# A change to a kernel

A Trainium2 kernel in Tile. Each change is traced through the code before it is run; then its result is given, and at the end why.

## The inputs

From the reference program:

~~~python
D_MODEL = 1024
BATCH = 1
SEQ = 1024
DEPTH = 1
DEC_BATCH = 8
DEC_SEQ = 16
PAST_LEN = 256
CHUNK = 64
EPS = 1e-6
CONV_W = 4
A_WIDTH = D_MODEL // 4
B_WIDTH = D_MODEL // 2
C_WIDTH = D_MODEL - A_WIDTH - B_WIDTH
A_HEADS = 4
A_HEAD_DIM = A_WIDTH // A_HEADS
LRU_C = 8.0
B_HEAD_DIM = 64
B_HEADS = B_WIDTH // B_HEAD_DIM
B_GROUPS = 2
B_HPG = B_HEADS // B_GROUPS
B_STATE = 128
B_CONV_DIM = B_WIDTH + 2 * B_GROUPS * B_STATE
C_HEADS = 4
C_KDIM = C_WIDTH // C_HEADS
C_VDIM = C_WIDTH // C_HEADS
D_FF = ((-(-8 * D_MODEL // 3)) + 255) // 256 * 256
SPLIT_SIZES = (A_WIDTH, A_WIDTH, B_WIDTH, B_CONV_DIM, B_HEADS, C_WIDTH, C_WIDTH, C_WIDTH, C_WIDTH)
SPLIT_IDX = tuple(int(v) for v in np.cumsum(SPLIT_SIZES)[:-1])
IN_COLS = sum(SPLIT_SIZES)
kernel_name = "hymba_rglru_ssd_hgrn2_stream_step"
~~~

## The kernel

This version passes the check below. Parts that the changes do not touch are left out, as marked.

~~~python
from contextlib import ExitStack
import numpy as np
import concourse.bass as bass
import concourse.tile as tile
from concourse import mybir
from concourse import bacc as _bacc
from concourse._compat import with_exitstack
from concourse.bass_utils import run_bass_kernel_spmd
F32 = mybir.dt.float32
F32R = mybir.dt.float32r
BF16 = mybir.dt.bfloat16
U8 = mybir.dt.uint8
AF = mybir.ActivationFunctionType
ALU = mybir.AluOpType
P = 128
D = 1024
KD = 8
NCHUNK = 3
TPC = 3
CH = TPC * P
NT = NCHUNK * TPC
NTOK = NT * P
NB = 8
DS = 16
DFF = 2816
NF = DFF // P
EPS = 1e-6
NLEV = 7
CORR = [1.0, 1.0 / 3, 1.0 / 5, 1.0 / 7, 1.0 / 9, 1.0 / 11, 1.0 / 13, 1.0 / 15]
V_N1, V_N2, V_CWA, V_CBA, V_BA, V_BX, V_LAM, V_CWB, V_CBB, V_FN = 0, 8, 16, 24, 26, 28, 30, 32, 64, 72
NV = 80
M_UP, M_US, M_BONE, M_SEQ, M_HS, M_RS = 0, 128, 256, 384, 392, 394
NM = 522
POS = [3, 0, 1, 2, 4, 5, 6, 7, 8]
TCARGS = dict(schedule_with_timeline_sim=True)
MPR = 2000
SB = 6
XB = 2
FM = 3
PB = dict(a=2, b=2, c=3, d=1)
TQ = 1
SQ = 1
PRI = 3000
WV = 4
def _consts():
    i = np.arange(P)
    seq = i // DS
    up = (i[:, None] <= i[None, :]).astype(np.float32)
    same = (seq[:, None] == seq[None, :]).astype(np.float32)
    m = np.zeros((P, NM), np.float32)
    m[:, M_UP:M_UP + P] = up
    m[:, M_US:M_US + P] = up * same
    m[:, M_BONE:M_BONE + P] = same
    m[:, M_SEQ:M_SEQ + NB] = seq[:, None] == np.arange(NB)[None, :]
    m[:, M_HS:M_HS + 2] = (i // 64)[:, None] == np.arange(2)[None, :]
    m[:, M_RS:M_RS + P] = i % DS != 0
    lev = np.zeros((P, NLEV, 64), np.float32)
    for li in range(NLEV):
        h = 64 >> li
        t = i.reshape(-1, 2, h)[:, 1].reshape(-1)
        lev[:, li] = (i[:, None] // (2 * h) == t[None, :] // (2 * h)) & ((i[:, None] // h) % 2 == 0)
    return np.concatenate([np.eye(P, dtype=np.float32), np.ones((P, P), np.float32), m], 1), lev
@with_exitstack
def hybrid_step(ctx, tc, xT, xTp, vec, rows, nrow, wch, wtk0, wtk1, wout, wgate, wup, wdown,
# ... lines 65 to 67 left out
    V, S, G, T = nc.vector, nc.scalar, nc.gpsimd, nc.tensor
    dma = nc.sync.dma_start
    cp = ctx.enter_context(tc.tile_pool(name="cp", bufs=1))
    xp = ctx.enter_context(tc.tile_pool(name="xp", bufs=1))
    wp = ctx.enter_context(tc.tile_pool(name="wp", bufs=3))
    io = ctx.enter_context(tc.tile_pool(name="io", bufs=1))
    ps = ctx.enter_context(tc.tile_pool(name="ps", bufs=1, space=bass.MemoryType.PSUM))
    dp = ctx.enter_context(tc.tile_pool(name="dp", bufs=1, space=bass.MemoryType.DRAM))
    ffd = dp.tile([NF, P, NTOK], F32, tag="ffd", name="ffd")
    x1d = dp.tile([P, KD, NTOK], F32, tag="x1d", name="x1d")
    xbcd = dp.tile([NT, P, 8 * P], F32, tag="xbcd", name="xbcd")
    zd = dp.tile([NT, P, 512], F32, tag="zd", name="zd")
    vod = dp.tile([NT, P, 512], F32, tag="vod", name="vod")
    qkbd = dp.tile([NT, P, 6 * P], F32, tag="qkbd", name="qkbd")
    mixd = dp.tile([NCHUNK, P, 2, KD, CH], F32, tag="mixd", name="mixd")
    ad = dp.tile([72, P], F32, tag="acd", name="acd")
    p1 = tc.tile_pool(name="p1", bufs=1)
    cio = cp.tile([P, 2 * P], F32, name="cio")
    vc = cp.tile([P, NV], F32, name="vc")
    cst = cp.tile([P, 4], F32, name="cst")
    V.memset(cst[:, 0:1], -0.5)
    V.memset(cst[:, 1:2], 0.5)
    V.memset(cst[:, 2:3], float(np.exp(1.0)))
    ident, ones = cio[:, 0:P], cio[:, P:2 * P]
    n1 = vc[:, V_N1:V_N1 + 8]
    n2 = vc[:, V_N2:V_N2 + 8]
    fn = vc[:, V_FN:V_FN + 8]
    rstd1 = cp.tile([P, NT], F32, name="rstd1")
    rrow = cp.tile([P, NTOK], F32, name="rrow")
    def bank(tag, name, shape):
        n = int(np.prod(shape))
        t = ps.tile([P, 512], F32, tag=tag, name=name, bufs=PB[tag])
        v = t[:, 0:n]
        if len(shape) == 2:
            v = v.rearrange("p (a b) -> p a b", b=shape[1])
        elif len(shape) == 3:
            v = v.rearrange("p (a b c) -> p a b c", b=shape[1], c=shape[2])
        return v
    def mm(out, lhsT, rhs, start=True, stop=True):
        T.matmul(out, lhsT, rhs, start=start, stop=stop)
    def mm3(out, a, b, start, stop):
        (ah, al), (bh, bl) = a, b
        T.matmul(out, ah, bh, start=start, stop=False)
        T.matmul(out, ah, bl, start=False, stop=False)
        T.matmul(out, al, bh, start=False, stop=stop)
    def feed():
        return tc.high_priority(offset=PRI)
    wcount, pcount, bcount = [0], [0], [0]
    def load_w(src, n, name, spare=False):
        raw = wp.tile([P, 1056], F32, tag="wraw", name=f"wr_{name}", bufs=2)
        if spare:
            hi, lo = [pg.tile([P, 1024], F32R, tag=t, name=f"wx_{t}") for t in ("s1p", "g1")]
        else:
            hi = wp.tile([P, 1056], F32R, tag="whi", name=f"wh_{name}")
            lo = wp.tile([P, 1056], F32R, tag="wlo", name=f"wl_{name}")
        with feed():
            dma(raw[:, 0:n], src)
            S.activation(hi[:, 0:n], raw[:, 0:n], AF.Copy)
            wcount[0] += 1
            e = V if wcount[0] % WV == 0 else G
            e.tensor_tensor(lo[:, 0:n], raw[:, 0:n], hi[:, 0:n].bitcast(F32), ALU.subtract)
        return hi, lo
    def wk(w, k, n):
        return w[0][:, k * n:(k + 1) * n], w[1][:, k * n:(k + 1) * n]
    def powc(out, x, c):
        n = x.shape[1]
        G.tensor_tensor(out, x, cst[:, c:c + 1].to_broadcast([P, n]), ALU.pow)
    def rstd_from(out, ss, n):
        V.tensor_scalar(out, ss, 1.0 / n, EPS, ALU.mult, ALU.add)
        powc(out, out, 0)
    def split(dst_hi, dst_lo, src, eng):
        S.activation(dst_hi, src, AF.Copy)
        eng.tensor_tensor(dst_lo, src, dst_hi.bitcast(F32), ALU.subtract)
    pr = p1.__enter__()
    cm = pr.tile([P, NM], F32, name="cm")
    lev = pr.tile([P, NLEV, 64], U8, name="lev")
    rw = pr.tile([P, 24], F32, name="rw")
    nwr = pr.tile([P, 768], F32, name="nwr")
    wbd = pr.tile([P, 4, P], F32, name="wbd")
# ... lines 147 to 150 left out
    def load_cm():
        if "cm" not in st:
            st["cm"] = dma(cio, cmat[:, 0:2 * P])
    def row_scale(rs, sq, c, name):
        load_cm()
        pc = bank("d", f"pss{name}", [TPC])
        for i in range(TPC):
            for j, x in enumerate(sq):
                mm(pc[:, i:i + 1], x[:, i * P:(i + 1) * P], ones[:, 0:1], j == 0, j == len(sq) - 1)
        rstd_from(rs, pc, D)
        dg = io.tile([P, CH], F32, tag="tq", name=f"dg{name}", bufs=TQ)
        for i in range(TPC):
            V.tensor_scalar(dg[:, i * P:(i + 1) * P], ident, rs[:, i:i + 1], None, ALU.mult)
        pb = bank("d", f"prr{name}", [CH])
        mm(pb, ones, dg)
        V.tensor_copy(rrow[:, c * CH:(c + 1) * CH], pb)
    def add_sq(sq, x, k, name, eng):
        if k == 0:
            S.activation(sq, x, AF.Square)
        else:
            tq = io.tile([P, CH], F32, tag="tq", name=f"tq{name}_{k}", bufs=TQ)
            S.activation(tq, x, AF.Square)
            eng.tensor_tensor(sq, sq, tq, ALU.add)
    def slot(c, name, dt=F32R):
        return xp.tile([P, 2, KD, CH], dt, tag=f"hT{c}", name=name)
    def norm1(c):
        hT = slot(c, f"hT{c}")
        st["hT", c] = hT
        xg = []
        for k in range(0, KD, 3):
            n = min(3, KD - k)
            x = pr.tile([P, 3, CH], F32, tag="S", name=f"xk{c}_{k}", bufs=SB)
            dma(x[:, 0:n, :], xT[c, :, k * CH:(k + n) * CH].rearrange("p (k s) -> p k s", s=CH))
            xg.append(x[:, 0:n, :])
            for j in range(n):
                w = n1[:, k + j:k + j + 1]
                S.activation(hT[:, 0, k + j, :], x[:, j, :], AF.Copy, scale=w)
                V.scalar_tensor_tensor(hT[:, 1, k + j, :], x[:, j, :], w, hT[:, 0, k + j, :].bitcast(F32),
                                       ALU.mult, ALU.subtract)
        for g, x in enumerate(xg):
            S.activation(x, x, AF.Square)
            if g:
                sq = xg[0][:, 0:x.shape[1], :]
                (V if c == 0 else G).tensor_tensor(sq, sq, x, ALU.add)
        row_scale(rstd1[:, c * TPC:(c + 1) * TPC], [xg[0][:, j, :] for j in range(3)], c, f"1{c}")
    def ch_tile(m, name):
        w = st.pop(("w", name), None) or load_w(wch[m], 1024, name)
        for c in range(NCHUNK):
            hT = st["hT", c]
            tg = "a"
            if name[0] in "fq":
                tg = "aabbccc"[pcount[0] % 7]
                pcount[0] += 1
            pm = bank(tg, f"pm{name}_{c}", [CH])
            for k in range(KD):
                mm3(pm, wk(w, k, P), (hT[:, 0, k, :], hT[:, 1, k, :]), k == 0, k == KD - 1)
            yield c, pm
    def tok_piece(w, n, name, ts=range(NT)):
        for t in ts:
            hT, i = st["hT", t // TPC], t % TPC
            pm = bank("a", f"pt{name}_{t}", [n])
            for k in range(KD):
                mm3(pm, (hT[:, 0, k, i * P:(i + 1) * P], hT[:, 1, k, i * P:(i + 1) * P]),
                    wk(w[k // 4], k % 4, n), k == 0, k == KD - 1)
            yield t, pm
    def stile(name, dt=F32):
        return pr.tile([P, NTOK], dt, tag="S", name=name, bufs=SB)
    def plain_tile(m, name):
        out = stile(name)
        for c, pm in ch_tile(m, name):
            cs = slice(c * CH, (c + 1) * CH)
            with feed():
                V.tensor_tensor(out[:, cs], pm, rrow[:, cs], ALU.mult)
        return out
    def conv_tile(m, q, cw, cb, name):
        out = stile(name)
        raw = pr.tile([P, NB * 19 + 3 + 1024], F32, tag="raw", name=f"raw{name}")
        rs = raw[:, 0:NB * 19].rearrange("p (b s) -> p b s", s=19)
        rp = raw[:, NB * 19:]
        G.tensor_copy(rs[:, :, 0:3], cvs[:, q])
        G.memset(rp[:, 0:3], 0.0)
        for c, pm in ch_tile(m, name):
# ... lines 233 to 249 left out
    def mix_a(j):
# ... lines 251 to 253 left out
        t1, t2 = stile(f"a1_{j}"), stile(f"a2_{j}")
# ... lines 255 to 260 left out
        t4, t3 = stile(f"a4_{j}"), stile(f"a3_{j}")
        S.activation(t4, t1, AF.Exp, bias=sp2[:, 2 + j:3 + j], scale=sp2[:, 2 + j:3 + j])
        S.activation(t1, t1, AF.Tanh, bias=sp2[:, j:j + 1], scale=sp2[:, j:j + 1])
# ... lines 264 to 271 left out
        sm = pr.tile([P, NB], F32, tag="sm", name=f"sm{j}")
# ... lines 273 to 285 left out
        S.activation(t4, t4, AF.Tanh, scale=float(np.sqrt(2.0 / np.pi)))
# ... lines 287 to 290 left out
        for hl, v in enumerate((yh, yl)):
            for p, t, n in ((0, 1, 3), (3, 0, 1), (4, 4, 2), (6, 6, 3)):
                dma(mixd[p // TPC, :, hl, j, p % TPC * P:(p % TPC + n) * P], v[:, t * P:(t + n) * P].bitcast(F32))
    def to_tiles(dst, src):
        dma(dst.rearrange("t p s -> p t s"), src.rearrange("p (t s) -> p t s", s=P))
    def proj_f(j):
        f = plain_tile(14 + j, f"f{j}")
        ct, bc = stile(f"ct{j}"), stile(f"bc{j}")
        S.activation(ct, f, AF.Tanh, scale=0.5)
        S.activation(ct, ct, AF.Abs)
        S.activation(ct, ct, AF.Ln, bias=cst[:, 1:2], scale=0.5)
# ... lines 302 to 309 left out
    def proj_q(j):
        q = plain_tile(12 + j, f"q{j}")
        S.activation(q, q, AF.Silu)
        to_tiles(qkbd[:, :, j * P:(j + 1) * P], q)
    def proj_vdt():
        w = [load_w(wtk0[h], 1056, f"t0{h}") for h in range(2)]
        for t, pm in tok_piece(w, 264, "v"):
            r = rstd1[:, t:t + 1]
            sg = pr.tile([P, 256], F32, tag="stg", name=f"vs{t}", bufs=2)
            with feed():
                V.scalar_tensor_tensor(dtr[:, t * 8:t * 8 + 8], pm[:, 0:8], r, dtb, ALU.mult, ALU.add)
                S.activation(sg, pm[:, 8:264], AF.Copy, scale=r)
                dma(vod[t, :, 0:256], sg)
    def proj_gate(w, name, dst, ts=range(NT)):
        for t, pm in tok_piece(w, 256, name, ts):
            sg = pr.tile([P, 256], F32, tag="stg", name=f"gs{name}{t}", bufs=2)
            th = pr.tile([P, 256], F32, tag="th", name=f"th{name}{t}", bufs=2)
            with feed():
                S.activation(sg, pm, AF.Copy, scale=rstd1[:, t:t + 1])
                S.activation(th, sg, AF.Tanh, scale=0.5)
                V.scalar_tensor_tensor(sg, th, 1.0, sg, ALU.add, ALU.mult)
                dma(dst[t], sg)
    def proj_og():
        w = [load_w(wtk1[2, h], 1024, f"t3{h}") for h in range(2)]
        proj_gate(w, "og", vod[:, :, 256:512])
    def proj_z():
        for c in range(NCHUNK):
            for g in range(2):
                w = [load_w(wtk1[g, h], 1024, f"t1{g}{h}{c}") for h in range(2)]
                proj_gate(w, f"z{g}", zd[:, :, g * 256:g * 256 + 256], range(c * TPC, (c + 1) * TPC))
    def proj_xbc():
        for m in range(8):
            x = conv_tile(4 + m, 2 + m, [vc[:, V_CWB + j * 8 + m:V_CWB + j * 8 + m + 1] for j in range(4)],
                          vc[:, V_CBB + m:V_CBB + m + 1], f"b{m}")
            with feed():
                S.activation(x, x, AF.Silu)
            to_tiles(xbcd[:, :, m * P:(m + 1) * P], x)
    def halves(ap, m):
        v = ap.rearrange("p j (b two m) -> p (j b) two m", two=2, m=m)
        return v[:, :, 0, :], v[:, :, 1, :]
    def mix_c(t):
        samp, first = t == 0, t == 1
        qkb = pr.tile([P, 6, P], F32, tag="ld1", name=f"qkb{t}", bufs=2)
        dma(qkb.rearrange("p a s -> p (a s)"), qkbd[t])
        vo = pr.tile([P, 512], F32, tag="ld2", name=f"vo{t}", bufs=2)
# ... lines 355 to 358 left out
        l0 = 3 if samp else 0
        for lg in range(l0, NLEV, 2):
            ls = range(lg, min(lg + 2, NLEV))
            W = pr.tile([P, 2, 2, P], F32, tag="W", name=f"W{t}_{lg}", bufs=2)
# ... lines 363 to 370 left out
            Q = qbd[(lg // 2) % 2]
# ... lines 372 to 387 left out
        qe = pr.tile([P, 2, P], F32, tag="qe", name=f"qe{t}")
        ke = pr.tile([P, 2, P], F32, tag="ke", name=f"ke{t}")
        G.tensor_tensor(qe, q, kk, ALU.mult)
        pd = bank("b", f"pd{t}", [4])
        for j in range(2):
            mm(pd[:, j * 2:j * 2 + 2], qe[:, j, :], hsel)
        d0 = pr.tile([P, 4], F32, tag="d0", name=f"d0{t}")
# ... lines 395 to 397 left out
        ebl = pr.tile([P, 2, nb], F32, tag="ebl", name=f"ebl{t}")
        bv = bt.rearrange("p j (b s) -> p (j b) s", s=w)
# ... lines 400 to 405 left out
        qx = pr.tile([P, 2, P], F32, tag="qx", name=f"qx{t}")
# ... lines 407 to 411 left out
        kt = pr.tile([P, 256], F32, tag="kt", name=f"kt{t}")
        S.activation(kt, pk.rearrange("p a b -> p (a b)"), AF.Copy)
        po = [bank("c", f"po{t}_{r}", [2, 64]) for r in range(2)]
        if samp:
            sc0 = pr.tile([P, 2, NB, 64], F32, tag="S", name="sc0", bufs=SB)
# ... lines 417 to 430 left out
        if samp:
            V.tensor_tensor(sc0.rearrange("p j b v -> p (j b) v"), sc0.rearrange("p j b v -> p (j b) v"),
                            ebl.rearrange("p j b -> p (j b)").unsqueeze(2).to_broadcast([P, 16, 64]), ALU.mult)
            for j in range(2):
                pn = bank("c", f"pnc{j}", [NB, 64])
                for hh in range(2):
                    h = 2 * j + hh
                    for b in range(0, NB, 4):
                        vm = pr.tile([P, 4, 64], F32, tag="th", name=f"vm{h}{b}", bufs=2)
# ... lines 440 to 455 left out
        o = pr.tile([P, 4, 64], F32, tag="oc", name=f"oc{t}")
# ... lines 457 to 461 left out
        ss = pr.tile([P, 1], F32, tag="ssc", name=f"ssc{t}", bufs=2)
# ... lines 463 to 466 left out
        pm = bank("d", f"pmc{t}", [2, P])
        for j in range(2):
            T.transpose(pm[:, j, :], of[:, j * P:(j + 1) * P], ident)
        mo = pr.tile([P, 2, 2, P], F32R, tag="mo", name=f"mo{t}")
# ... lines 471 to 491 left out
    NH = 8 * NT
    def ssd_steps():
# ... lines 494 to 497 left out
        pb = bank("d", "pacs", [2, NH])
# ... lines 499 to 509 left out
        at = pr.tile([NH, P], F32, tag="sm2", name="acT")
        V.tensor_copy(at, pt[0:NH, :])
        dma(ad, at)
        dab = pr.tile([P, NB, 8], F32, tag="oc", name="dab")
# ... lines 514 to 518 left out
    def mix_b(t, last):
        samp, first = t == 0, t == 1
# ... lines 521 to 523 left out
        cs = slice(i * P, (i + 1) * P)
        bcount[0] += 1
        if bcount[0] % 2:
            wk6 = [pr.tile([P, 1024], F32, tag="S", name=f"wb{t}_{j}", bufs=SB) for j in range(6)]
        else:
            wk6 = [st["ws"][:, j, :] for j in range(6)]
        xb = wk6[0].rearrange("p (m s) -> p m s", s=P)
# ... lines 531 to 534 left out
        for g in range(2):
            L = wk6[2][:, g * 512:g * 512 + 512].rearrange("p (h s) -> p h s", s=P)
# ... lines 537 to 554 left out
        for g in range(2):
            L = Lg[g]
# ... lines 557 to 566 left out
        if samp:
            for b in range(NB):
# ... lines 569 to 575 left out
                bm = pr.tile([P, 2, P], F32, tag="ke", name=f"bm{b}")
# ... lines 577 to 596 left out
        py = bank("c", f"py{t}", [8, 64])
# ... lines 598 to 608 left out
        ss = pr.tile([P, 2], F32, tag="ssb", name=f"ssb{t}", bufs=2)
# ... lines 610 to 617 left out
        pm = bank("d", f"pmb{t}", [4, P])
# ... lines 619 to 630 left out
    def mixt(c):
        mT = slot(2 - c, f"mT{c}")
        st["mT", c] = mT
        for hl in range(2):
            for ks in ((0, 2), (6, 8)):
                G.dma_start(mT[:, hl, ks[0]:ks[1], :], mixd[c, :, hl, ks[0]:ks[1], :])
        for hl in range(2):
            G.dma_start(mT[:, hl, 2:6, 0:2 * P], mixd[c, :, hl, 2:6, 0:2 * P])
    def w_out(c):
        mT = st["mT", c]
        cs = slice(c * CH, (c + 1) * CH)
        sq = io.tile([P, CH], F32, tag="sq", name=f"sq2{c}", bufs=SQ)
        for m in range(KD):
            if m % 3 == 0:
                xg = io.tile([P, 1280], F32, tag="xTin", name=f"xr{c}_{m}", bufs=XB)
                n = min(3, KD - m)
                dma(xg[:, 0:n * CH], xTp[c, :, m * CH:(m + n) * CH])
            xr = xg[:, m % 3 * CH:(m % 3 + 1) * CH]
            w = load_w(wout[m], 1024, f"o{m}{c}")
            pm = bank("a", f"pw{c}_{m}", [CH])
            for k in range(KD):
                mm3(pm, wk(w, k, P), (mT[:, 0, k, :], mT[:, 1, k, :]), k == 0, k == KD - 1)
            with feed():
                V.tensor_tensor(xr, xr, pm, ALU.add)
                dma(x1d[:, m, cs], xr)
                add_sq(sq, xr, m, f"2{c}", V)
        r = io.tile([P, TPC], F32, tag="r2", name=f"r2_{c}", bufs=2)
        row_scale(r, [sq], c, f"2{c}")
# ... lines 659 to 663 left out
    levf = pr.tile([P, NLEV, 64], F32, tag="raw", name="levf")
# ... lines 665 to 671 left out
    cvs = pr.tile([P, 10, NB, 3], F32, name="cvs")
    dma(cvs[:, 0:2], sca)
    dma(cvs[:, 2:10], scb)
    cvp = pr.tile([P, 10, 3], F32, name="cvp")
    h0t = pr.tile([P, 2, NB], F32, name="h0t")
    dma(h0t, h0)
    hca = pr.tile([P, 2], F32, name="hca")
    hb = cp.tile([P, 4], F32, name="hb")
    V.tensor_scalar(hb, vc[:, V_BA:V_BA + 4], 0.5, None, ALU.mult)
    spt = pr.tile([P, 4 * NH], F32, name="spt")
    nl = cp.tile([P, 4], F32, name="nl")
    V.tensor_scalar(nl[:, 0:2], vc[:, V_LAM:V_LAM + 2], -1.0, None, ALU.mult)
    softplus(nl[:, 2:4], nl[:, 0:2], spt, 2)
    sp2 = cp.tile([P, 4], F32, name="sp2")
    V.tensor_scalar(sp2[:, 0:2], nl[:, 2:4], 2.0, None, ALU.mult)
    V.tensor_scalar(sp2[:, 2:4], nl[:, 2:4], -4.0, None, ALU.mult)
    arow = cp.tile([P, 8], F32, name="arow")
    G.tensor_tensor(arow, cst[:, 2:3].to_broadcast([P, 8]), rw[:, 8:16], ALU.pow)
    V.tensor_scalar(arow, arow, -1.0, None, ALU.mult)
    Sb = pr.tile([P, 512], F32, name="Sb")
    Sc = pr.tile([P, 2, 64], F32, name="Sc")
    att_c = [pr.tile([P, 4, P], F32, name=f"attc{j}") for j in range(2)]
    for a in att_c:
        G.memset(a, 0.0)
    qbd = [pr.tile([P, 2, 2, 2, 64], F32, name=f"qbd{j}") for j in range(2)]
    for a in qbd:
        G.memset(a, 0.0)
    zw = [pr.tile([P, 2, 240], F32, name=f"zw{j}") for j in range(2)]
    for a in zw:
        G.memset(a, 0.0)
    dtr = pr.tile([P, NH], F32, name="dtr")
    sml = pr.tile([P, 6, NH], F32, name="sml")
    etb = pr.tile([P, NB, 8], F32, name="etb")
# ... lines 705 to 726 left out
    st["ws"] = xp.tile([P, 6, 1024], F32, tag="hT0", name="ws")
    st["s0f"] = xp.tile([P, NB, 512], F32, tag="hT1", name="s0f")
    dma(st["s0f"], s0b)
    for c in range(NCHUNK):
        ts = [POS.index(c * TPC + i) for i in range(TPC)]
        for t in ts:
            if t == ts[-1]:
                mixt(c)
            with tc.high_priority(offset=MPR):
                mix_b(t, t == ts[-1])
        if c == 1:
            w_out(0)
    p1.__exit__(None, None, None)
    w_out(1)
    pg = ctx.enter_context(tc.tile_pool(name="p2", bufs=1))
    BN, BO = (256, 320), (0, 512)
    B0 = [pg.tile([P, 2, 7, 256], F32R, tag=f"b0_{k}", name=f"b0_{k}") for k in range(4)]
    B1 = []
    B11, B21, B22, T1, T4, T2, T3 = range(7)
    def b_part(s, k, hl, lo, n):
        if s == 0:
            return B0[k][:, hl, lo:lo + n, :]
        u = k * 2 + hl
        if lo < 3:
            t, o = (0, u * 3) if u < 5 else (1, 0) if u == 5 else (2, (u - 6) * 3)
        else:
            t, o = (0, 15) if u == 0 else (1, 3 + (u - 1) * 4) if u < 5 else (2, 6 + (u - 5) * 4)
        o += lo - (3 if lo >= 3 else 0)
        return B1[t][:, o * 320:(o + n) * 320].rearrange("p (j s) -> p j s", s=320)
    def build(s):
        n, o = BN[s], BO[s]
        if s == 0:
            x0 = xp.tile([P, 4, 4, 256], F32, tag="hT2", name="x0")
        else:
            B1.extend(xp.tile([P, 19 * 320], F32R, tag=f"hT{j}", name=f"b1_{j}") for j in range(3))
        for k in range(4):
            if s == 0:
                t = x0[:, k]
            else:
                t = (pg if k % 3 == 0 else io).tile([P, 1280], F32, tag=("xb", "xTin", "xTin")[k % 3], name=f"xb{k}",
                                                    bufs=(1, XB, XB)[k % 3])
                t = t.rearrange("p (j s) -> p j s", s=n)
            for j, kk, h in ((0, k, 0), (1, k + 4, 0), (2, k + 4, 1), (3, k, 1)):
                dma(t[:, j, :], x1d[:, kk, o + h * n:o + h * n + n])
                V.scalar_tensor_tensor(t[:, j, :], t[:, j, :], n2[:, kk:kk + 1], rrow[:, o + h * n:o + h * n + n],
                                       ALU.mult, ALU.mult)
            split(b_part(s, k, 0, 0, 3), b_part(s, k, 1, 0, 3), t[:, 0:3, :], V if s else G)
            for d, x, z in ((0, 3, 0), (3, 2, 3), (2, 2, 0), (1, 1, 2)):
                V.tensor_tensor(t[:, d, :], t[:, x, :], t[:, z, :], ALU.subtract)
            split(b_part(s, k, 0, 3, 4), b_part(s, k, 1, 3, 4), t, V)
    def a_parts(w, pair, name, single):
        def pairs(src, nm, eng=G):
            hi = wp.tile([P, 1056], F32R, tag="whi", name=f"ah_{nm}")[:, 0:1024]
            lo = wp.tile([P, 1056], F32R, tag="wlo", name=f"al_{nm}")[:, 0:1024]
            split(hi, lo, src, eng)
            return hi, lo
        with feed():
            ra, rb = [wp.tile([P, 1056], F32, tag="wraw", name=f"wr_{name}{j}", bufs=2)[:, 0:1024] for j in range(2)]
            for j, r in enumerate((ra, rb)):
                dma(r, w[2 * pair + j])
            s1 = pg.tile([P, 512], F32, tag="s1", name=f"s1_{name}")
            s1p = pg.tile([P, 2, 512], F32R, tag="s1p", name=f"s1p_{name}")
            g0 = pairs(ra, f"{name}0")
            V.tensor_tensor(s1, rb[:, 0:512], rb[:, 512:1024], ALU.add)
            V.tensor_tensor(rb[:, 0:512], ra[:, 0:512], rb[:, 0:512], ALU.subtract)
            V.tensor_tensor(ra[:, 0:512], s1, ra[:, 0:512], ALU.subtract)
            V.tensor_tensor(ra[:, 512:1024], ra[:, 512:1024], ra[:, 0:512], ALU.subtract)
            g2 = pairs(ra, f"{name}2")
            g1 = pairs(rb, f"{name}1", V if single else G)
            split(s1p[:, 0, :], s1p[:, 1, :], s1, V)
        def half(g, j):
            return g[0][:, j * 512:j * 512 + 512], g[1][:, j * 512:j * 512 + 512]
        return dict(A11=half(g0, 0), A12=half(g0, 1), S1=(s1p[:, 0, :], s1p[:, 1, :]), S3=half(g1, 0),
                    A22=half(g1, 1), S2=half(g2, 0), S4=half(g2, 1))
    def gate_up(pair, ss, tag):
        gt = {s: pg.tile([P, 2, 2, BN[s]], F32, tag=f"g{s}", name=f"g{s}_{tag}") for s in ss}
        for w, up in ((wgate, False), (wup, True)):
            nm = f"{'gu'[up]}{tag}"
            tm = {}
            for s in ss:
                tm[s] = [pg.tile([P, BN[s]], F32, tag=f"pt{s}{j}", name=f"pt{s}{j}_{nm}") for j in range(3)]
            A = a_parts(w, pair, nm, len(ss) == 1)
            def prod(a, b, s):
                pm = bank("abcabcdc"[pcount[0] % 8], f"p{a}{s}_{nm}", [BN[s]])
                pcount[0] += 1
                for k in range(4):
                    ks = slice(k * P, (k + 1) * P)
                    mm3(pm, (A[a][0][:, ks], A[a][1][:, ks]),
                        (b_part(s, k, 0, b, 1)[:, 0, :], b_part(s, k, 1, b, 1)[:, 0, :]), k == 0, k == 3)
                return pm
            def out(s, i, h, x, pm):
                g, u = gt[s][:, i, h, :], tm[s][0]
                if up:
                    V.tensor_tensor(u, x, pm, ALU.add)
                    G.tensor_tensor(g, g, u, ALU.mult)
                else:
                    V.tensor_tensor(g, x, pm, ALU.add)
                    S.activation(g, g, AF.Silu)
            for sp in ((1,), (0,)) if up and pair == NF // 2 - 1 else (ss,):
                for s in sp:
                    S.activation(tm[s][0], prod("A11", B11, s), AF.Copy)
                for s in sp:
                    V.tensor_tensor(tm[s][1], tm[s][0], prod("S2", T2, s), ALU.add)
                for s in sp:
                    out(s, 0, 0, tm[s][0], prod("A12", B21, s))
                for s in sp:
                    V.tensor_tensor(tm[s][2], tm[s][1], prod("S3", T3, s), ALU.add)
                for s in sp:
                    pm = prod("S1", T1, s)
                    V.tensor_tensor(tm[s][1], tm[s][1], pm, ALU.add)
                    out(s, 1, 1, tm[s][2], pm)
                for s in sp:
                    out(s, 1, 0, tm[s][2], prod("A22", T4, s))
                for s in sp:
                    out(s, 0, 1, tm[s][1], prod("S4", B22, s))
        for s in ss:
            for j in range(2):
                dma(ffd[2 * pair + j, :, BO[s]:BO[s] + 2 * BN[s]], gt[s][:, j].rearrange("p h s -> p (h s)"))
    w_out(2)
    build(0)
    gate_up(0, (0,), "0a")
    build(1)
    gate_up(0, (1,), "0b")
    for pair in range(1, NF // 2):
        gate_up(pair, (0, 1), str(pair))
    e0 = xp.tile([P, 5, NTOK], F32, tag="hT0", name="e0")
    e1 = xp.tile([P, 5, NTOK], F32, tag="hT1", name="e1")
    e2 = xp.tile([P, 2, 2, NTOK], F32R, tag="hT2", name="e2")
    def acc(m, cs):
        return e0[:, m, cs] if m < 5 else e1[:, m - 5, cs]
    def finish(c, sq):
        cs = slice(c * CH, (c + 1) * CH)
        r = io.tile([P, TPC], F32, tag="r2", name=f"r3_{c}", bufs=2)
        row_scale(r, [sq[:, j, :] for j in range(2)], c, f"3{c}")
        for m in range(KD):
            am = acc(m, cs)
            if c == 0 or m % (2 if c == 1 else 3) == 1:
                S.activation(am, am, AF.Copy, scale=fn[:, m:m + 1])
                G.tensor_tensor(am, am, rrow[:, cs], ALU.mult)
            else:
                V.scalar_tensor_tensor(am, am, fn[:, m:m + 1], rrow[:, cs], ALU.mult, ALU.mult)
            dma(y[c, :, m, :], am)
    sqs = []
    for i in range(NF // 2 - 1):
        final = i == NF // 2 - 2
        ff, wds = [], []
        for f in range(2 * i, 2 * i + (4 if final else 2)):
            j = f % 2
            fr = e1[:, 3 + j, :]
            if f // 2 % 3 == 0:
                fv = e2[:, j]
            else:
                fv = pg.tile([P, 2, NTOK], F32R, tag=f"b0_{f // 2 % 3 * 2 - 2 + j}", name=f"ff{f}")
            with feed():
                dma(fr, ffd[f])
                split(fv[:, 0, :], fv[:, 1, :], fr, G)
            ff.append(fv)
            wds.append(load_w(wdown[f], 1024, f"d{f}", f == NF - 1))
        if i == 0:
            for c in range(NCHUNK):
                cs = slice(c * CH, (c + 1) * CH)
                dma(e0[:, :, cs], x1d[:, 0:5, cs])
                dma(e1[:, 0:3, cs], x1d[:, 5:8, cs])
        for c in range(NCHUNK):
            cs = slice(c * CH, (c + 1) * CH)
            if final:
                sq = pg.tile([P, KD, CH], F32, tag=f"b0_{(2, 3, 2)[c]}", name=f"sq3{c}")
                sqs.append(sq)
            for m in range(KD):
                if final and c and m == FM:
                    finish(c - 1, sqs[c - 1])
                am = acc(m, cs)
                pd = bank("abcabcdc"[pcount[0] % 8], f"pdn{i}_{c}_{m}", [CH])
                pcount[0] += 1
                for j in range(len(ff)):
                    mm3(pd, wk(wds[j], m, P), (ff[j][:, 0, cs], ff[j][:, 1, cs]), j == 0, j == len(ff) - 1)
                with feed():
                    V.tensor_tensor(am, am, pd, ALU.add)
                    if final:
                        S.activation(sq[:, m, :], am, AF.Square)
                        if m > 1:
                            (V, G)[m % 2].tensor_tensor(sq[:, m % 2, :], sq[:, m % 2, :], sq[:, m, :], ALU.add)
    finish(NCHUNK - 1, sqs[-1])
def _lay(i):
    a = {k: np.ascontiguousarray(np.asarray(v)) for k, v in i.items()}
    cc = np.concatenate
    def vecs(*xs):
        return cc([np.asarray(x).reshape(-1, P) for x in xs], 0).T
    xs = a["x_sample"].reshape(1, P, D)
    xtok = cc([xs, a["x_prompt"].reshape(8, P, D)], 0)
    xT, xTp = [v.reshape(NCHUNK, CH, KD, P).transpose(0, 3, 2, 1).reshape(NCHUNK, P, KD * CH)
               for v in (xtok, xtok[np.argsort(POS)])]
    w = a["w_in"][0]
    def cht(w, c0, n):
        return w[:, c0:c0 + n].reshape(KD, P, n // P, P).transpose(2, 1, 0, 3).reshape(n // P, P, KD * P)
    def tok(w):
        n = w.shape[1]
        return w.reshape(2, 4, P, n).transpose(0, 2, 1, 3).reshape(2, P, 4 * n)
    wch = cc([cht(w, 0, 512), cht(w, 1024, 1024), cht(w, 2056, 512)], 0)
    wtk0 = tok(cc([w[:, 2048:2056], w[:, 2568:2824]], 1))
    wtk1 = np.stack([tok(w[:, 512:768]), tok(w[:, 768:1024]), tok(w[:, 2824:3080])])
    wo = a["w_out"][0]
    wout = cht(wo, 0, D)
    vec = vecs(a["norm1_w"], a["norm2_w"], a["rglru_conv_w"], a["rglru_conv_b"], a["rglru_ba"], a["rglru_bx"],
               a["rglru_lambda"], a["ssd_conv_w"], a["ssd_conv_b"], a["final_norm_w"])
    rows = cc([a["ssd_dt_bias"], a["ssd_a_log"], a["ssd_d"]], 1)
    nrow = cc([a["ssd_norm_w"], a["hgrn_norm_w"]], 1)
    wabd = np.stack([a["rglru_wa"][0].reshape(2, P, 64), a["rglru_wx"][0].reshape(2, P, 64)])
    wabd = wabd.reshape(4, P, 64).transpose(1, 0, 2)
    sca = a["state_rglru_conv"][0].reshape(NB, 3, 2, P).transpose(3, 2, 0, 1)
    scb = a["state_ssd_conv"][0].reshape(NB, 3, 8, P).transpose(3, 2, 0, 1)
    h0 = a["state_rglru_h"][0].reshape(NB, 2, P).transpose(2, 1, 0)
    s0b = a["state_ssd"][0].reshape(NB, 512, P).transpose(2, 0, 1)
    s0c = a["state_hgrn"][0].reshape(NB, 2, P, 64).transpose(2, 1, 0, 3)
    cmat, clev = _consts()
    return [xT, xTp, vec, rows, nrow, wch, wtk0, wtk1, wout,
            cht(a["w_ffn_gate"][0], 0, DFF), cht(a["w_ffn_up"][0], 0, DFF), a["w_ffn_down"][0].reshape(NF, P, D),
            wabd, sca, scb, h0, s0b, s0c, cmat, clev]
_OUTS = [(NCHUNK, P, KD, CH), (P, 2, 3), (P, 2), (P, 8, 3), (P, 512), (P, 2, 64),
         (P, 2, NB, 3), (P, 2, NB), (P, 8, NB, 3), (P, NB, 512), (P, 2, NB, 64)]
def _unlay(o):
    yy, pca, ph, pcb, psb, psc, sca, sh, scb, ssb, ssc = o
    yy = yy.transpose(0, 3, 2, 1).reshape(NT, P, D)[POS].reshape(NTOK, D)
    return (yy[P:].reshape(1, 1024, D), yy[:P].reshape(NB, DS, D),
            pca.transpose(2, 1, 0).reshape(1, 1, 3, 256), ph.T.reshape(1, 1, 256),
            pcb.transpose(2, 1, 0).reshape(1, 1, 3, 1024), psb.T.reshape(1, 1, 8, 64, 128),
            psc.transpose(1, 0, 2).reshape(1, 1, 4, 64, 64),
            sca.transpose(2, 3, 1, 0).reshape(1, NB, 3, 256), sh.transpose(2, 1, 0).reshape(1, NB, 256),
            scb.transpose(2, 3, 1, 0).reshape(1, NB, 3, 1024),
            ssb.transpose(1, 2, 0).reshape(1, NB, 8, 64, 128),
            ssc.transpose(2, 1, 0, 3).reshape(1, NB, 4, 64, 64))
def kernel(**inputs):
    arrays = [np.ascontiguousarray(x) for x in _lay(inputs)]
    nc = _bacc.Bacc("TRN2", target_bir_lowering=False, num_devices=1)
    feed, aps = {}, []
    for j, x in enumerate(arrays):
        name = f"in_{j}_dram"
        feed[name] = x
        aps.append(nc.dram_tensor(name, x.shape, mybir.dt.from_np(x.dtype), kind="ExternalInput").ap())
    outs = []
    for j, s in enumerate(_OUTS):
        outs.append(nc.dram_tensor(f"out_{j}_dram", s, F32, kind="ExternalOutput").ap())
    with tile.TileContext(nc, **TCARGS) as tc:
        hybrid_step(tc, *aps, *outs)
    r = run_bass_kernel_spmd(nc, [feed], core_ids=[0]).results[0]
    return tuple(np.ascontiguousarray(v) for v in _unlay([np.asarray(r[f"out_{j}_dram"]) for j in range(len(_OUTS))]))
~~~

## The check

Each version is built for the chip and then run in the instruction-level simulator with its race detector on. The run must end, and the outputs must be finite and agree with the reference within bounds. A version can fail by a data race, a semaphore race, a deadlock, NaN or inf, wrong values, a read of memory that it has not written, or a refusal by the build. The simulator fills memory that was never written with NaN and refuses most reads of bytes that still belong to an earlier tile. Tile gives a tile its slot at its first write; tiles of one tag take their slots in the order in which the code first writes them, while other ready work may be reordered; a deadlock over slots is found when the kernel is built. The race detector takes semaphore waits and drains, with what follows from them, as order. Queue order serves between TensorE's matmuls and transposes, except in the row-tile case below; on another engine it does not order a compute instruction's write after an earlier compute instruction's read, whatever the distance. It also counts as data races, when nothing orders them, two engines on one PSUM bank and 32-partition quadrant, reads included; two matmuls from different row tiles of one tiling mode into one bank and quadrant; and two Pool instructions in which different Q7 cores both read or both write the same 16 partitions, the cores being counted from each operand's start partition. A wait on an engine's compute instruction covers its earlier compute instructions. Most reads of SBUF or PSUM bytes last written under another tensor's name are refused, padding included.

## Change 1, to the kernel above

~~~diff
--- before.py
+++ after.py
@@ -73,7 +73,7 @@
     io = ctx.enter_context(tc.tile_pool(name="io", bufs=1))
     ps = ctx.enter_context(tc.tile_pool(name="ps", bufs=1, space=bass.MemoryType.PSUM))
     dp = ctx.enter_context(tc.tile_pool(name="dp", bufs=1, space=bass.MemoryType.DRAM))
-    ffd = dp.tile([NF, P, NTOK], F32, tag="ffd", name="ffd")
+    ffd = dp.tile([NF // 2, P, 7 * NTOK // 2], F32, tag="ffd", name="ffd")
     x1d = dp.tile([P, KD, NTOK], F32, tag="x1d", name="x1d")
     xbcd = dp.tile([NT, P, 8 * P], F32, tag="xbcd", name="xbcd")
     zd = dp.tile([NT, P, 512], F32, tag="zd", name="zd")
@@ -112,7 +112,7 @@
         T.matmul(out, al, bh, start=False, stop=stop)
     def feed():
         return tc.high_priority(offset=PRI)
-    wcount, pcount, bcount = [0], [0], [0]
+    wcount, pcount, bcount = [0], [0, 0], [0]
     def load_w(src, n, name, spare=False):
         raw = wp.tile([P, 1056], F32, tag="wraw", name=f"wr_{name}", bufs=2)
         if spare:
@@ -840,8 +840,16 @@
                 for s in sp:
                     out(s, 0, 1, tm[s][1], prod("S4", B22, s))
         for s in ss:
-            for j in range(2):
-                dma(ffd[2 * pair + j, :, BO[s]:BO[s] + 2 * BN[s]], gt[s][:, j].rearrange("p h s -> p (h s)"))
+            n, o = BN[s], 7 * BO[s] // 2
+            b11, b12, b21, b22 = [gt[s][:, i, h, :] for i in range(2) for h in range(2)]
+            t1, t2, t3 = tm[s]
+            V.tensor_tensor(t1, b12, b11, ALU.subtract)
+            V.tensor_tensor(t3, b22, b12, ALU.subtract)
+            V.tensor_tensor(t2, b22, t1, ALU.subtract)
+            V.tensor_tensor(b12, b21, t2, ALU.subtract)
+            dma(ffd[pair, :, o:o + 4 * n], gt[s].rearrange("p i h s -> p (i h s)"))
+            for j in range(3):
+                dma(ffd[pair, :, o + (4 + j) * n:o + (5 + j) * n], tm[s][j])
     w_out(2)
     build(0)
     gate_up(0, (0,), "0a")
@@ -849,64 +857,190 @@
     gate_up(0, (1,), "0b")
     for pair in range(1, NF // 2):
         gate_up(pair, (0, 1), str(pair))
-    e0 = xp.tile([P, 5, NTOK], F32, tag="hT0", name="e0")
-    e1 = xp.tile([P, 5, NTOK], F32, tag="hT1", name="e1")
-    e2 = xp.tile([P, 2, 2, NTOK], F32R, tag="hT2", name="e2")
-    def acc(m, cs):
-        return e0[:, m, cs] if m < 5 else e1[:, m - 5, cs]
-    def finish(c, sq):
-        cs = slice(c * CH, (c + 1) * CH)
-        r = io.tile([P, TPC], F32, tag="r2", name=f"r3_{c}", bufs=2)
-        row_scale(r, [sq[:, j, :] for j in range(2)], c, f"3{c}")
-        for m in range(KD):
-            am = acc(m, cs)
-            if c == 0 or m % (2 if c == 1 else 3) == 1:
-                S.activation(am, am, AF.Copy, scale=fn[:, m:m + 1])
-                G.tensor_tensor(am, am, rrow[:, cs], ALU.mult)
+    E = [xp.tile([P, 6144], F32R, tag=f"hT{j}", name=f"e{j}") for j in range(3)]
+    AS = [pg.tile([P, 3584], F32R, tag=f"b0_{k}", name=f"as{k}") for k in range(4)]
+    GRP = [(0,)] + [(f, f + 1) for f in range(1, NF // 2, 2)]
+    D11, DT4, D21, D22, DT1, DT2, DT3 = range(7)
+    A11, A12, A22, S2, S4, S1, S3 = range(7)
+    def a_view(g, mp):
+        nf = len(GRP[g])
+        if g == 0:
+            v = (E[2][:, 3584:5376], AS[3][:, 0:1792], AS[3][:, 1792:3584], AS[2][:, 0:1792])[mp]
+        else:
+            v = AS[mp]
+        return v.rearrange("p (a f o s) -> p a f o s", a=2, f=nf, s=P)
+    def b_part2(s, j, q, m):
+        n = BN[s]
+        if s == 1 or j == 0:
+            v = E[j if s else 2][:, 0:14 * n].rearrange("p (a o s) -> p a o s", a=2, s=n)
+            return v[:, 0, q:q + m], [(q, v[:, 1, q:q + m])]
+        hi = E[2][:, 3584:5376].rearrange("p (o s) -> p o s", s=n)
+        l0 = E[1][:, 4480:6016].rearrange("p (o s) -> p o s", s=n)
+        l1 = E[2][:, 5376:5632].rearrange("p (o s) -> p o s", s=n)
+        e = min(q + m, 6)
+        return hi[:, q:q + m], ([(q, l0[:, q:e])] if q < 6 else []) + ([(6, l1)] if q + m == 7 else [])
+    def stage(n, name):
+        k = pcount[1] % 4
+        pcount[1] += 1
+        if k == 3 and n <= NTOK:
+            return rrow[:, 0:n]
+        if k == 1:
+            return pg.tile([P, 1280], F32, tag="xb", name=name)[:, 0:n]
+        return io.tile([P, 1280], F32, tag="xTin", name=name, bufs=XB)[:, 0:n]
+    def prep_b(g, s):
+        n, o = BN[s], 7 * BO[s] // 2
+        with feed():
+            for j, f in enumerate(GRP[g]):
+                for q, m in ((0, 4), (4, 3)):
+                    t = stage(m * n, f"fr{g}{s}{j}{q}")
+                    dma(t, ffd[f, :, o + q * n:o + (q + m) * n])
+                    t = t.rearrange("p (o s) -> p o s", s=n)
+                    hi, ls = b_part2(s, j, q, m)
+                    S.activation(hi, t, AF.Copy)
+                    for q2, lo in ls:
+                        m2 = lo.shape[1]
+                        (V if g == 0 and q else G).tensor_tensor(
+                            lo, t[:, q2 - q:q2 - q + m2], hi[:, q2 - q:q2 - q + m2].bitcast(F32), ALU.subtract)
+    def prep_a(g, mp):
+        fs = GRP[g]
+        t = stage(512 * len(fs), f"wd{g}_{mp}")
+        v = a_view(g, mp)
+        with feed():
+            dma(t, wdown[mp, :, fs[0] * 512:(fs[0] + len(fs)) * 512])
+            t = t.rearrange("p (f q s) -> p f q s", q=4, s=P)
+            split(v[:, 0, :, 0:3], v[:, 1, :, 0:3], t[:, :, 0:3], G)
+            V.tensor_tensor(t[:, :, 2], t[:, :, 3], t[:, :, 2], ALU.add)
+            V.tensor_tensor(t[:, :, 3], t[:, :, 0], t[:, :, 3], ALU.subtract)
+            V.tensor_tensor(t[:, :, 0], t[:, :, 2], t[:, :, 0], ALU.subtract)
+            V.tensor_tensor(t[:, :, 1], t[:, :, 1], t[:, :, 0], ALU.subtract)
+            split(v[:, 0, :, 3:7], v[:, 1, :, 3:7], t, V)
+    acc = {}
+    def acc_slots():
+        u = {0: [], 1: []}
+        for tag, n in (("whi", 3), ("wlo", 3), ("wraw", 2)):
+            for j in range(n):
+                t = wp.tile([P, 1056], F32, tag=tag, name=f"ac_{tag}{j}", **(dict(bufs=2) if tag == "wraw" else {}))
+                u[1] += [t[:, i * 320:(i + 1) * 320] for i in range(3)]
+        for tag, w, n in (("s1", 512, 2), ("s1p", 1024, 4), ("g0", 1024, 4), ("g1", 1280, 5),
+                          ("pt00", 256, 1), ("pt01", 256, 1), ("pt02", 256, 1), ("pt10", 320, 1), ("pt11", 320, 1),
+                          ("pt12", 320, 1), ("tq", CH, 1), ("sq", CH, 1), ("ac", 256, 1)):
+            t = (io if tag in ("tq", "sq") else pg).tile([P, w], F32, tag=tag, name=f"ac_{tag}")
+            u[0] += [t[:, i * 256:(i + 1) * 256] for i in range(n)]
+        for s in range(2):
+            for mp in range(4):
+                for a in range(6):
+                    acc[s, mp, a] = u[s][mp * 6 + a]
+    C11, U2, W7, Y5, C12, C21 = range(6)
+    def products(g, s, mp):
+        nf = len(GRP[g])
+        first, final = g == 0, g == len(GRP) - 1
+        av = a_view(g, mp)
+        bv = []
+        for j in range(nf):
+            bv.append([(x[:, 0], ls[0][1][:, 0]) for x, ls in (b_part2(s, j, b, 1) for b in range(7))])
+        c11, u2, w7, y5, c12, c21 = [acc[s, mp, a] for a in range(6)]
+        def prod(a, b):
+            pm = bank("abcabcdc"[pcount[0] % 8], f"pd{g}_{s}{mp}{a}", [BN[s]])
+            pcount[0] += 1
+            for j in range(nf):
+                mm3(pm, (av[:, 0, j, a], av[:, 1, j, a]), bv[j][b], j == 0, j == nf - 1)
+            return pm
+        def add(x, pm, new=None):
+            with feed():
+                if first and new is not None:
+                    if new is S:
+                        S.activation(x, pm, AF.Copy)
+                    else:
+                        V.tensor_copy(x, pm)
+                else:
+                    V.tensor_tensor(x, x, pm, ALU.add)
+        if final:
+            n = BN[s]
+            xr = io.tile([P, 1280], F32, tag="xTin", name=f"xr3{s}{mp}", bufs=XB)[:, 0:4 * n]
+            xr = xr.rearrange("p (i h s) -> p i h s", i=2, h=2)
+            dma(xr, x1d[:, 2 * mp:2 * mp + 2, BO[s]:BO[s] + 2 * n].rearrange("p i (h s) -> p i h s", h=2))
+            G.tensor_tensor(c12, c12, xr[:, 0, 1], ALU.add)
+            G.tensor_tensor(c21, c21, xr[:, 1, 0], ALU.add)
+            G.tensor_tensor(c11, c11, xr[:, 0, 0], ALU.add)
+        pm = prod(A11, D11)
+        add(c11, pm, S)
+        add(u2, pm, V)
+        add(u2, prod(S2, DT2))
+        add(y5, prod(S1, DT1), S)
+        if final:
+            with feed():
+                G.tensor_tensor(xr[:, 1, 1], xr[:, 1, 1], y5, ALU.add)
+                V.tensor_tensor(y5, y5, u2, ALU.add)
+                V.tensor_tensor(c12, c12, y5, ALU.add)
+                V.tensor_tensor(w7, w7, u2, ALU.add)
+        add(c12, prod(S4, D22), V)
+        add(w7, prod(S3, DT3), S)
+        if final:
+            with feed():
+                V.tensor_tensor(c21, c21, w7, ALU.add)
+                V.tensor_tensor(w7, w7, xr[:, 1, 1], ALU.add)
+        add(c21, prod(A22, DT4), V)
+        add(c11, prod(A12, D21))
+    def squares(s, mp):
+        with feed():
+            for h in (1, 0):
+                for i in range(2):
+                    x = acc[s, mp, ((C11, C12), (C21, W7))[i][h]]
+                    sq = acc[s, 0, (U2, Y5)[h]]
+                    if mp == 0 and i == 0:
+                        S.activation(sq, x, AF.Square)
+                    else:
+                        t = pg.tile([P, 1280], F32, tag="xb", name=f"t3{s}{mp}{h}{i}")[:, 0:BN[s]]
+                        S.activation(t, x, AF.Square)
+                        V.tensor_tensor(sq, sq, t, ALU.add)
+    def finish(s):
+        n = BN[s]
+        with feed():
+            for h in (1, 0):
+                cs = slice(BO[s] + h * n, BO[s] + h * n + n)
+                sq = acc[s, 0, (U2, Y5)[h]]
+                parts = [(o, min(P, n - o)) for o in range(0, n, P)]
+                pc = bank("d", f"pf{s}{h}", [len(parts)])
+                rs = io.tile([P, len(parts)], F32, tag="r2", name=f"r3{s}{h}", bufs=2)
+                dg = pg.tile([P, 1280], F32, tag="xb", name=f"dg{s}{h}")[:, 0:n]
+                for i, (o, w) in enumerate(parts):
+                    mm(pc[0:w, i:i + 1], sq[:, o:o + w], ones[:, 0:1])
+                    V.tensor_scalar(rs[0:w, i:i + 1], pc[0:w, i:i + 1], 1.0 / D, EPS, ALU.mult, ALU.add)
+                    G.tensor_tensor(rs[0:w, i:i + 1], rs[0:w, i:i + 1], cst[0:w, 0:1], ALU.pow)
+                    V.tensor_scalar(dg[0:w, o:o + w], ident[0:w, 0:w], rs[0:w, i:i + 1], None, ALU.mult)
+                pb = bank("d", f"pr{s}{h}", [n])
+                for i, (o, w) in enumerate(parts):
+                    mm(pb[:, o:o + w], ones[0:w, :], dg[0:w, o:o + w])
+                r = rrow[:, cs]
+                V.tensor_copy(r, pb)
+                for m in range(KD):
+                    x = acc[s, m // 2, ((C11, C12), (C21, W7))[m % 2][h]]
+                    if m % 3 == 1:
+                        S.activation(x, x, AF.Copy, scale=fn[:, m:m + 1])
+                        G.tensor_tensor(x, x, r, ALU.mult)
+                    else:
+                        V.scalar_tensor_tensor(x, x, fn[:, m:m + 1], r, ALU.mult, ALU.mult)
+                    dma(y[:, m, cs], x)
+    prep_b(0, 1)
+    for mp in range(4):
+        prep_a(0, mp)
+    acc_slots()
+    prep_b(0, 0)
+    for g in range(len(GRP)):
+        final = g == len(GRP) - 1
+        for s in (1, 0):
+            for mp in range(4):
+                products(g, s, mp)
+                if final:
+                    squares(s, mp)
+                elif s == 0:
+                    for q in ((0, 1, (), (2, 3)) if g == 0 else range(4))[mp:mp + 1]:
+                        for x in np.atleast_1d(q):
+                            prep_a(g + 1, int(x))
+            if final:
+                finish(s)
             else:
-                V.scalar_tensor_tensor(am, am, fn[:, m:m + 1], rrow[:, cs], ALU.mult, ALU.mult)
-            dma(y[c, :, m, :], am)
-    sqs = []
-    for i in range(NF // 2 - 1):
-        final = i == NF // 2 - 2
-        ff, wds = [], []
-        for f in range(2 * i, 2 * i + (4 if final else 2)):
-            j = f % 2
-            fr = e1[:, 3 + j, :]
-            if f // 2 % 3 == 0:
-                fv = e2[:, j]
-            else:
-                fv = pg.tile([P, 2, NTOK], F32R, tag=f"b0_{f // 2 % 3 * 2 - 2 + j}", name=f"ff{f}")
-            with feed():
-                dma(fr, ffd[f])
-                split(fv[:, 0, :], fv[:, 1, :], fr, G)
-            ff.append(fv)
-            wds.append(load_w(wdown[f], 1024, f"d{f}", f == NF - 1))
-        if i == 0:
-            for c in range(NCHUNK):
-                cs = slice(c * CH, (c + 1) * CH)
-                dma(e0[:, :, cs], x1d[:, 0:5, cs])
-                dma(e1[:, 0:3, cs], x1d[:, 5:8, cs])
-        for c in range(NCHUNK):
-            cs = slice(c * CH, (c + 1) * CH)
-            if final:
-                sq = pg.tile([P, KD, CH], F32, tag=f"b0_{(2, 3, 2)[c]}", name=f"sq3{c}")
-                sqs.append(sq)
-            for m in range(KD):
-                if final and c and m == FM:
-                    finish(c - 1, sqs[c - 1])
-                am = acc(m, cs)
-                pd = bank("abcabcdc"[pcount[0] % 8], f"pdn{i}_{c}_{m}", [CH])
-                pcount[0] += 1
-                for j in range(len(ff)):
-                    mm3(pd, wk(wds[j], m, P), (ff[j][:, 0, cs], ff[j][:, 1, cs]), j == 0, j == len(ff) - 1)
-                with feed():
-                    V.tensor_tensor(am, am, pd, ALU.add)
-                    if final:
-                        S.activation(sq[:, m, :], am, AF.Square)
-                        if m > 1:
-                            (V, G)[m % 2].tensor_tensor(sq[:, m % 2, :], sq[:, m % 2, :], sq[:, m, :], ALU.add)
-    finish(NCHUNK - 1, sqs[-1])
+                prep_b(g + 1, s)
 def _lay(i):
     a = {k: np.ascontiguousarray(np.asarray(v)) for k, v in i.items()}
     cc = np.concatenate
@@ -938,15 +1072,17 @@
     h0 = a["state_rglru_h"][0].reshape(NB, 2, P).transpose(2, 1, 0)
     s0b = a["state_ssd"][0].reshape(NB, 512, P).transpose(2, 0, 1)
     s0c = a["state_hgrn"][0].reshape(NB, 2, P, 64).transpose(2, 1, 0, 3)
+    wd = a["w_ffn_down"][0].reshape(NF // 2, 2, P, 4, 2, P).transpose(3, 2, 0, 4, 1, 5)
+    wd = wd.reshape(4, P, NF // 2, 4, P)[:, :, :, [0, 1, 3, 2]].reshape(4, P, NF // 2 * 512)
     cmat, clev = _consts()
     return [xT, xTp, vec, rows, nrow, wch, wtk0, wtk1, wout,
-            cht(a["w_ffn_gate"][0], 0, DFF), cht(a["w_ffn_up"][0], 0, DFF), a["w_ffn_down"][0].reshape(NF, P, D),
+            cht(a["w_ffn_gate"][0], 0, DFF), cht(a["w_ffn_up"][0], 0, DFF), wd,
             wabd, sca, scb, h0, s0b, s0c, cmat, clev]
-_OUTS = [(NCHUNK, P, KD, CH), (P, 2, 3), (P, 2), (P, 8, 3), (P, 512), (P, 2, 64),
+_OUTS = [(P, KD, NTOK), (P, 2, 3), (P, 2), (P, 8, 3), (P, 512), (P, 2, 64),
          (P, 2, NB, 3), (P, 2, NB), (P, 8, NB, 3), (P, NB, 512), (P, 2, NB, 64)]
 def _unlay(o):
     yy, pca, ph, pcb, psb, psc, sca, sh, scb, ssb, ssc = o
-    yy = yy.transpose(0, 3, 2, 1).reshape(NT, P, D)[POS].reshape(NTOK, D)
+    yy = yy.transpose(2, 1, 0).reshape(NT, P, D)[POS].reshape(NTOK, D)
     return (yy[P:].reshape(1, 1024, D), yy[:P].reshape(NB, DS, D),
             pca.transpose(2, 1, 0).reshape(1, 1, 3, 256), ph.T.reshape(1, 1, 256),
             pcb.transpose(2, 1, 0).reshape(1, 1, 3, 1024), psb.T.reshape(1, 1, 8, 64, 128),
~~~

### Trace

1. Hunks in order.
- `ffd` becomes [11, 128, 4032] fp32 in DRAM.
- `pcount` gains a second counter.
- Tail of `gate_up`: four VectorE subtracts into `tm[s]` and `b12`, then four DMAs per set into `ffd`.
- The down projection is replaced. New tiles: `E` (tags hT0-2, 6144 F32R), `AS` (tags b0_0-3), staging in `xTin`, `xb` or `rrow`, accumulators on wp, pg and io tags, one new tag `ac`. PSUM tags a-d.
- `wd` is relaid as [4, 128, 5632]; `y` becomes [128, 8, 1152]; `_unlay` follows.

2. `ffd` ranges. s=0: n=256, o=0, columns 0:1792. s=1: n=320, o=1792, columns 1792:4032. Every column is written once per pair. The flattened `gt` order is b11, b12 (now T4), b21, b22, then t1, t2, t3. This matches `D11, DT4, D21, D22, DT1, DT2, DT3`. T1=B12−B11, T3=B22−B12, T2=B22−T1, T4=B21−T2; `b12` is overwritten after both its reads. `tm[s]` are the up-pass tiles, free after the last `out`.

3. Weights. After the transpose the axes are (mp, p, pair, i, k), so q runs A11, A12, A21, A22; `[0, 1, 3, 2]` gives A11, A12, A22, A21. The first `split` stores parts 0:3 = A11, A12, A22. Then t2=A21+A22=S1, t3=A11−A21=S3, t0=S1−A11=S2, t1=A12−S2=S4. Parts 3:7 = S2, S4, S1, S3, the declared order.

4. Algebra. P1=A11·B11, U2=P1+S2·T2, y5=S1·T1, w7=S3·T3.
- C11=P1+A12·B21.
- C12=S4·B22+U2+y5.
- C22=U2+w7+y5, formed in `w7` through `xr[:, 1, 1]`, which takes `y5` before `y5 += u2`.
- C21=U2+w7+A22·T4. With A11=A12=0 and A21=0: S1=S2=A22, S3=0, so C21=A22(T2+B21−T2)=A22·B21, as required.
On the final trip `w7 += u2` precedes `add(w7, prod(S3, DT3))`; `c21 += w7` precedes `w7 += xr[:, 1, 1]`. Each residual is added once. On g=0 `new` is given for the first touch of c11, u2, y5, c12, w7, c21.

5. Views. `a_view` needs 2·nf·7·128 = 1792 or 3584 columns; both fit. `E[0]` and `E[1]` use 0:4480 for s=1. `E[2]` uses 0:3584 for s=0, j=0. For j=1, hi is 3584:5376, `l0` is `E[1]` 4480:6016 (6 parts), `l1` is 5376:5632. For q=4, m=3: `l0[:, 4:6]` and `l1`, with t slices 0:2 and 2:3. `E[2][:, 3584:5376]` also holds the g=0, mp=0 weights; `prep_b(1, 0)` overwrites it only after all g=0 products in program order. Slot size: 6144·4 = 24576 B equals 2·8·384·4.

6. Prefetch of weights at g=0, s=0: after mp0, `prep_a(1,0)` to `AS[0]` (unused by g=0); after mp1, `AS[1]`; after mp2, `np.atleast_1d(())` is empty; after mp3, `AS[2]` and `AS[3]`, whose g=0 readers are mp3, mp1 and mp2. For g≥1 `AS[mp]` is rewritten after `products(g, 0, mp)`, its last reader.

7. Does staging in `rrow` clash? It is chosen only for n ≤ 1152. `build(1)` holds its last old reads. In `finish`, `rrow[:, cs]` is rewritten after all preps (none occur in the final group), s=1 at 512:1152 and s=0 at 0:512. It is one tile, so the tracked write-after-read edges apply.

8. Accumulator slots. `u[1]`: 8 tiles × 3 = 24 pieces of 320 (960 ≤ 1056). `whi` and `wlo` have 3 slots from `bufs=3`, `wraw` has 2; their earlier tiles end with the last `gate_up`. `u[0]`: 2+4+4+5+6+1+1+1 = 24. Each tag has one slot. Widths match the old tags: `s1p` 2·512, `g0` 4·256, `g1` 4·320. The earlier holders are released by DMAs into `ffd`, which wait on nothing later. Growth is the 1 KiB tag `ac`; the total is not formed here.

9. Slot cycle on `xTin` (2 slots) and `xb` (1)? Each staged tile is released when its splits finish, and those wait on earlier products only. Example: `prep_b(1,1)` waits on g=0, s=1 matmuls, which need `prep_a(0,·)`, staged earlier in write order. `prep_a(0,0)` writes `E[2]`, which waits for `b1_2` to be released by the last `gate_up` matmuls, none of which need a staged tile. In the final group `xr` is held across one `products` call; `t3…` and `dg` on `xb` are used one after another. In `finish`, bank d has one slot: `pc` is last read before `pb` is first written. A later `prod` on tag d waits for `pb`, which depends only on s=1 work and precedes it in tag order. No cycle appears.

10. `squares`: sums go to `acc[s, 0, U2]` and `acc[s, 0, Y5]`, dead after the final `products(·, s, 0)`. h=0 takes C11 and C21, h=1 takes C12 and W7, which are features 2mp and 2mp+1.

11. `finish`, s=0: parts (0,128), (128,128); all operands span 128 partitions. s=1: parts (0,128), (128,128), (256,64). The `pc` matmul for the third part has K=128, M=64, so only the column count shrinks; `pc[64:128, 2]` and `rs[64:128, 2]` are never read. The Pool `pow` on `rs[0:64]` and `cst[0:64]` starts at partition 0, so each core keeps to its own 16 partitions. `dg[64:128, 256:320]` is unread.

12. The broadcast matmuls: `mm(pb[:, o:o + w], ones[0:w, :], dg[0:w, o:o + w])`. Parts 0 and 1 have K=128; part 2 has K=64 at rows 0-63, M=128, and all write one bank and all four quadrants. Each has `start=True` and writes its own columns, so clearing the written-bits loses no data. Is this a cross-row-tile conflict? The Trainium skill, "PSUM — Partial Sum Buffer", says different row tiles of one tiling mode must not write one bank and quadrant at once. The K=64 matmul starts at row 0 like the others, so no two different row tiles of one mode meet. The Trainium skill, "TensorE: Matmul & The Clock Gate", states that matmuls start and end in program order, which orders the rest.

13. PSUM readers: in `add(c11, pm, S)` then `add(u2, pm, V)`, two engines read one bank on g=0. `pm` is a single tile, and Tile serializes same-bank pairs of two engines within a tensor. Every VectorE add has at most one PSUM input; GpSimd touches only SBUF operands.

14. Dtypes and output. `E` and `AS` are written by `split`-style copies and subtracts into F32R views, and read by matmuls only after such writes. Accumulators are fp32. `y[:, m, cs]` covers all 8 × 1152 columns; `transpose(2, 1, 0)` gives token, then m·128+p. The host wrapper lines that pass `wdown` and `y` are left out.

15. Weighing. Indices, algebra and slot order close. The remaining risks are SBUF room for `ac`, the extra rounding of the seven-product scheme, and, riskiest, the K=64 matmul into `pb`, closed by `ones[0:w, :]` starting at row 0. The version is expected to pass.

Verdict before the run: it passes the check (chance of passing: 66 in 100).

### Result

The version passed the check.

## Why change 1 passed

A near version was refused by the build:

~~~text
ValueError: only gpsimd can initiate dmas that cast (dtypes that differ, or float32r to float32r), but attempted to cast in_=AP(tensor=Tile(name='ffd_72', shape=VecI64([11, 128, 4032]), dtype=dt.float32r, base_partition=0, manual_sbuf_range=None, manual_base_name=None, donated_from=None), offset=1792, ap=[[4032, 128], [320, 4], [1, 320]], const_val=None, runtime_checks=(), dep_tracking_offset=None) to out=AP(tensor=Tile(name='e0_11649', shape=VecI64([128, 6144]), dtype=dt.float32r, base_partition=0, manual_sbuf_range=None, manual_base_name=None, donated_from=None), offset=2240, ap=[[6144, 128], [320, 4], [1, 320]], const_val=None, runtime_checks=(), dep_tracking_offset=None)
[cut]
~~~

From that version to this one (the hunks that bear on the fault; 6 others are left out):

~~~diff
--- before.py
+++ after.py
@@ -870,27 +870,39 @@
             v = AS[mp]
         return v.rearrange("p (a f o s) -> p a f o s", a=2, f=nf, s=P)
-    def b_pieces(s, j):
+    def b_part2(s, j, q, m):
         n = BN[s]
         if s == 1 or j == 0:
             v = E[j if s else 2][:, 0:14 * n].rearrange("p (a o s) -> p a o s", a=2, s=n)
-            return [(0, v[:, 0, 0:4], v[:, 1, 0:4]), (4, v[:, 0, 4:7], v[:, 1, 4:7])]
+            return v[:, 0, q:q + m], [(q, v[:, 1, q:q + m])]
         hi = E[2][:, 3584:5376].rearrange("p (o s) -> p o s", s=n)
         l0 = E[1][:, 4480:6016].rearrange("p (o s) -> p o s", s=n)
         l1 = E[2][:, 5376:5632].rearrange("p (o s) -> p o s", s=n)
-        return [(0, hi[:, 0:4], l0[:, 0:4]), (4, hi[:, 4:6], l0[:, 4:6]), (6, hi[:, 6:7], l1)]
+        e = min(q + m, 6)
+        return hi[:, q:q + m], ([(q, l0[:, q:e])] if q < 6 else []) + ([(6, l1)] if q + m == 7 else [])
+    def stage(n, name):
+        k = pcount[1] % 4
+        pcount[1] += 1
+        if k == 3 and n <= NTOK:
+            return rrow[:, 0:n]
+        if k == 1:
+            return pg.tile([P, 1280], F32, tag="xb", name=name)[:, 0:n]
+        return io.tile([P, 1280], F32, tag="xTin", name=name, bufs=XB)[:, 0:n]
     def prep_b(g, s):
         n, o = BN[s], 7 * BO[s] // 2
         with feed():
             for j, f in enumerate(GRP[g]):
-                for q, hi, lo in b_pieces(s, j):
-                    m = hi.shape[1]
-                    src = ffd[f, :, o + q * n:o + (q + m) * n].rearrange("p (o s) -> p o s", s=n)
-                    dma(lo, src.bitcast(F32R))
-                for q, hi, lo in b_pieces(s, j):
-                    S.activation(hi, lo.bitcast(F32), AF.Copy)
-                    (V if g == 0 and q else G).tensor_tensor(lo, lo.bitcast(F32), hi.bitcast(F32), ALU.subtract)
+                for q, m in ((0, 4), (4, 3)):
+                    t = stage(m * n, f"fr{g}{s}{j}{q}")
+                    dma(t, ffd[f, :, o + q * n:o + (q + m) * n])
+                    t = t.rearrange("p (o s) -> p o s", s=n)
+                    hi, ls = b_part2(s, j, q, m)
+                    S.activation(hi, t, AF.Copy)
+                    for q2, lo in ls:
+                        m2 = lo.shape[1]
+                        (V if g == 0 and q else G).tensor_tensor(
+                            lo, t[:, q2 - q:q2 - q + m2], hi[:, q2 - q:q2 - q + m2].bitcast(F32), ALU.subtract)
     def prep_a(g, mp):
         fs = GRP[g]
-        t = io.tile([P, 1280], F32, tag="xTin", name=f"wd{g}_{mp}", bufs=XB)[:, 0:512 * len(fs)]
+        t = stage(512 * len(fs), f"wd{g}_{mp}")
         v = a_view(g, mp)
         with feed():
~~~

The change holds because no DMA that it adds writes a float32r tile. `E` and `AS` are declared F32R, and `dma` is `nc.sync.dma_start`. The deciding rule is in the message: only gpsimd may issue a DMA that casts, and float32r to float32r counts as a cast. The Trainium skill, "DMA: Bandwidth & Descriptors", agrees: a float32r destination always casts, and casting belongs to the GpSimd path.

The near version loaded `ffd` straight into the low halves with `dma(lo, src.bitcast(F32R))`. The message fixes the call. Source offset 1792 is `7 * BO[1] // 2`. Destination offset 2240 is 7·320, the low half of `e0`. The pattern `[320, 4]` is the first piece of `prep_b(0, 1)`.

The passing version first takes `t = stage(m * n, ...)`, which returns F32 memory on every branch (`rrow`, tag `xb`, tag `xTin`). Then `dma(t, ffd[f, :, o + q * n:o + (q + m) * n])` copies F32 to F32. `S.activation(hi, t, AF.Copy)` and the subtract into `lo` produce the F32R halves on compute engines. The pieces `(0, 4), (4, 3)` keep a load at most 4·320 = 1280 columns, exactly the staging width, and `n <= NTOK` keeps that size out of the 1152-column `rrow`. `prep_a` stages `wdown` the same way. On the chip: not run.

The trace in hindsight. Step 14 held the deciding fact, that copies and subtracts write `E` and `AS`, but it never tested DMA dtypes against the issuing queue; step 15 ranked the K=64 matmul riskiest instead.

Step 8 is false in "The earlier holders are released by DMAs into `ffd`". That holds for `g0`, `g1` and the six `pt` tags. `s1` ends at its `split`, `s1p` at matmuls, `tq` and `sq` in `w_out(2)`; `ac` had no earlier holder.

Step 13 rested on Tile's serializing, and step 14 on left-out lines binding `y`. Step 14 is false in "The host wrapper lines that pass `wdown` and `y` are left out": `kernel` is printed, and `wd` and `wdown` both stand twelfth among the inputs; only the signature lines that name `y` are missing. The result settles room for `ac` and the rounding, and, for the simulator alone, the `pb` matmuls and the shared-bank reads.

To carry over. When a change adds F32R tiles that are filled from DRAM, check the destination dtype and issuing queue of each new DMA: a sync-queue DMA may not write float32r, even from a bitcast source. Where loads pass through F32 staging tiles, check the largest piece against the staging width.
